# A change to a kernel

A Trainium2 kernel in Tile for eight cores. Each change is traced through the code before it is run; then its result is given, and at the end why.

## The inputs

From the reference program:

~~~python
D_MODEL = 2048
BATCH = 1
SEQ = 256
DEPTH = 1
DN_HEADS = 16
DN_DK = 128
DN_DV = 128
DN_CONV = 4
DN_CHUNK = 64
DN_QK = DN_HEADS * DN_DK
DN_V = DN_HEADS * DN_DV
DA_HEADS = 16
DA_HEAD_DIM = 64
DA_V_DIM = 2 * DA_HEAD_DIM
DA_QK = DA_HEADS * 2 * DA_HEAD_DIM
DA_V = DA_HEADS * DA_V_DIM
Q_BLOCK = 128
D_FF = -(-8 * D_MODEL // (3 * 256)) * 256
DEEPNORM_ALPHA = (2 * DEPTH) ** 0.25
DEEPNORM_BETA = (8 * DEPTH) ** -0.25
LN_EPS = 1e-5
RMS_EPS = 1e-6
IN_SIZES = (DN_QK, DN_QK, DN_V, DN_V, DN_HEADS, DN_HEADS, DA_QK, DA_QK, DA_V, D_MODEL, D_MODEL)
D_IN = sum(IN_SIZES)
kernel_name = 'hybrid_gdn_diffattn_alibi_deepnorm'
_drawn_inputs = setup_float32
def setup_float32(seed: int = 0) -> dict:
    key = jax.random.key(0)
    ks = jax.random.split(key, 16)
    f32 = jnp.float32
    bounds = _partition_bounds()
    def dense(k, shape, fan_in, gain=1.0):
        return jax.random.normal(k, shape, f32) * (gain * fan_in ** -0.5)
    col_scale = np.ones((D_IN,), np.float32)
    col_scale[bounds[2]:bounds[3]] = DEEPNORM_BETA
    col_scale[bounds[8]:bounds[9]] = DEEPNORM_BETA
    x = jax.random.normal(ks[0], (BATCH, SEQ, D_MODEL), f32)
    w_in = dense(ks[1], (DEPTH, D_MODEL, D_IN), D_MODEL) * jnp.asarray(col_scale)
    conv_w = dense(ks[2], (DEPTH, DN_CONV, 2 * DN_QK + DN_V), DN_CONV)
    a_log = jnp.log(jax.random.uniform(ks[3], (DEPTH, DN_HEADS), f32, 1.0, 16.0))
    dt = jnp.exp(jax.random.uniform(ks[4], (DEPTH, DN_HEADS), f32, math.log(1e-3), math.log(1e-1)))
    dt_bias = dt + jnp.log(-jnp.expm1(-dt))
    dn_norm_w = 1.0 + 0.02 * jax.random.normal(ks[5], (DEPTH, DN_DV), f32)
    da_lambda = 0.1 * jax.random.normal(ks[6], (DEPTH, 4, DA_HEAD_DIM), f32)
    da_norm_w = 1.0 + 0.02 * jax.random.normal(ks[7], (DEPTH, DA_V_DIM), f32)
    w_branch_a = dense(ks[8], (DEPTH, DN_V, D_MODEL), DN_V, DEEPNORM_BETA)
    w_branch_b = dense(ks[9], (DEPTH, DA_V, D_MODEL), DA_V, DEEPNORM_BETA)
    w_out = dense(ks[10], (DEPTH, D_MODEL, D_MODEL), D_MODEL, DEEPNORM_BETA)
    ln_g = 1.0 + 0.02 * jax.random.normal(ks[11], (DEPTH, 2, D_MODEL), f32)
    ln_b = 0.02 * jax.random.normal(ks[12], (DEPTH, 2, D_MODEL), f32)
    w_gate = dense(ks[13], (DEPTH, D_MODEL, D_FF), D_MODEL, DEEPNORM_BETA)
    w_up = dense(ks[14], (DEPTH, D_MODEL, D_FF), D_MODEL, DEEPNORM_BETA)
    w_down = dense(ks[15], (DEPTH, D_FF, D_MODEL), D_FF, DEEPNORM_BETA)
    return {'x': x, 'w_in': w_in, 'conv_w': conv_w, 'a_log': a_log, 'dt_bias': dt_bias,
            'dn_norm_w': dn_norm_w, 'da_lambda': da_lambda, 'da_norm_w': da_norm_w,
            'w_branch_a': w_branch_a, 'w_branch_b': w_branch_b, 'w_out': w_out,
            'ln_g': ln_g, 'ln_b': ln_b, 'w_gate': w_gate, 'w_up': w_up, 'w_down': w_down}
def setup_float32(seed=0):
    import zlib
    import numpy as np
    out = dict(_drawn_inputs(seed))
    spreads = {}
    factors = {'a_log': 3.048, 'dn_norm_w': 8.0, 'da_lambda': 3.354, 'da_norm_w': 8.0}
    for name, (base, spread) in spreads.items():
        noise = np.random.default_rng([zlib.crc32(name.encode()), seed]).standard_normal(out[name].shape)
        drawn = base * np.exp(spread * noise) if base else spread * noise
        out[name] = __import__('jax').numpy.asarray(drawn.astype(out[name].dtype))
    for name, factor in factors.items():
        out[name] = (out[name] * factor).astype(out[name].dtype)
    return out
def setup_inputs():
    return {k: jnp.asarray(v).astype(jnp.bfloat16) for k, v in setup_float32(0).items()}
~~~

## The kernel

This version passes the check below. Parts that the changes do not touch are left out, as marked.

~~~python
import ml_dtypes
import numpy as np
import concourse.bass as bass
from concourse import mybir
F32 = mybir.dt.float32
BF = mybir.dt.bfloat16
AF = mybir.ActivationFunctionType
OP = mybir.AluOpType
AX = mybir.AxisListType
ALPHA = 2.0 ** 0.25
RMS_EPS = 1e-6
LN_EPS = 1e-5
SQS = (128 * RMS_EPS * 2.0 ** 13) ** 0.5
SYNC = mybir.DependencyInfo(mybir.DependencyClass.Sync, mybir.DependencyReason.DATA)
ALL = ("core_a", "core_b", "hbm")
DQ, DK, DV, DZ, DB, DA_, AQ, AK, AV, GA, GB = (
    0, 2048, 4096, 6144, 8192, 8208, 8224, 10272, 12320, 14368, 16416)
def input_shard_spec():
    return {
        "a_log": (None, ALL),
        "dt_bias": (None, ALL),
        "w_branch_a": (None, None, ALL),
        "w_branch_b": (None, None, ALL),
        "w_out": (None, None, ALL),
        "w_gate": (None, None, ALL),
        "w_up": (None, None, ALL),
        "w_down": (None, ALL, None),
    }
def _consts():
    i = np.arange(128)
    same = (i[:, None] // 64) == (i[None, :] // 64)
    le = i[:, None] <= i[None, :]
    c = {}
    c["ident"] = np.eye(128)
    c["sup"] = (i[:, None] > i[None, :]) & same
    c["tri"] = le & same
    c["tri64"] = (i[:, None] % 64) <= np.arange(64)[None, :]
    c["id64"] = (i[:, None] % 64) == np.arange(64)[None, :]
    c["big"] = np.where((i[:, None] % 64) > np.arange(64)[None, :], 1e30, 0.0)
    c["ones"] = np.ones((128, 128))
    c["onesi"] = np.full((128, 1), 1.0 / 128)
    c["oneq"] = np.full((128, 1), 2.0 ** -13)
    sel = np.zeros((128, 32))
    sel[i, i % 16] = 0.5
    c["sel"] = sel
    c["ch"] = np.stack([i < 64, i >= 64], 1)
    off, parts, n = {}, [], 0
    for k, v in c.items():
        off[k] = (n, v.shape[1])
        parts.append(v.astype(np.float32))
        n += v.shape[1]
    bfp = np.concatenate(parts, 1).astype(ml_dtypes.bfloat16)
    k = np.arange(256)
    dist = (128 + i)[:, None] - k[None, :]
    base = np.where(dist >= 0, -dist, -1e30).astype(np.float32)
    m4 = ((i[:, None] % 32) == (i[None, :] % 32)).astype(np.float32) * 0.25
    fp = np.concatenate([base, m4], 1).astype(np.float32)
    h = np.arange(1, 17, dtype=np.float64)
    slopes = (2.0 ** (-8.0 * h / 16)).astype(np.float32).reshape(8, 2)
    return off, bfp, fp, slopes
class Plan:
    def __init__(self):
        self.free = {"P": 0.0, "V": 0.0, "S": 0.0, "G": 0.0}
        self.ev, self.chains, self.cur, self.held = {}, [], None, {}
    def add(self, pri, gen, scope=None):
        self.chains.append({"pri": pri, "gen": gen, "t": 0.0, "last": None, "ev": [], "lock": None, "scope": scope})
    def op(self, eng, cost):
        c = self.cur
        if c is None:
            return
        start = max(self.free[eng], c["t"] + (0.2 if c["last"] not in (None, eng) else 0.0))
        self.free[eng] = c["t"] = start + cost
        c["last"] = eng
    def done(self, name, lag=0.0):
        self.ev[name] = (self.cur["t"] if self.cur else 0.0) + lag
    def side(self):
        return _Side(self)
    def release(self, name):
        self.held[name] -= 1
    def ready(self, c):
        if any(e not in self.ev for e in c["ev"]):
            return None
        if c["lock"] and self.held.get(c["lock"][0], 0) >= c["lock"][1]:
            return None
        t = c["t"] + (0.2 if c["last"] not in (None, "P") else 0.0)
        return max([t] + [self.ev[e] for e in c["ev"]])
# ... lines 87 to 127 left out
    def __init__(self, plan):
        self.p = plan
    def __enter__(self):
        self.save = (self.p.cur["t"], self.p.cur["last"])
    def __exit__(self, *a):
        self.p.cur["t"], self.p.cur["last"] = self.save
class Eng:
    def __init__(self, real, key, plan):
        self._a = (real, key, plan)
    def __getattr__(self, name):
        real, key, plan = self._a
# ... lines 139 to 163 left out
def kernel(tc, ins, outs):
    nc = tc.nc
    plan = Plan()
    V, S, G, T = (Eng(e, k, plan) for e, k in ((nc.vector, "V"), (nc.scalar, "S"), (nc.gpsimd, "G"), (nc.tensor, "P")))
# ... lines 168 to 170 left out
    sl_d = nc.inline_tensor(slopes, name="sl_tab")
    pidv = nc.vector.partition_id()
    ET = mybir.EngineType
    with tc.sbuf_pool(name="sb", bufs=1) as sb, tc.psum_pool(name="ps", bufs=1) as pp:
        def t_(name, shape, dt=BF, tag=None, bufs=1):
            if tag is None:
                return sb.tile(shape, dt, name=name)
            return sb.tile(shape, dt, name=name, tag=tag, bufs=bufs)
        def d_(name, shape, dt=BF, tag=None, bufs=1):
            if tag is None:
                return dnp.tile(shape, dt, name=name)
            return dnp.tile(shape, dt, name=name, tag=tag, bufs=bufs)
        late = []
        def l_(name, shape, dt=BF, tag=None, bufs=1):
            if tag is None:
                return late[0].tile(shape, dt, name=name)
            return late[0].tile(shape, dt, name=name, tag=tag, bufs=bufs)
        cnt = [0]
        def ps(tag, shape, dt=F32):
            cnt[0] += 1
            return pp.tile(shape, dt, name=f"{tag}_{cnt[0]}", tag=tag, bufs={"acc": 2, "op": 2, "dn": 4}[tag])
        og = [[t_(f"og{b}{t}", [128, 16, 128]) for t in range(2)] for b in range(2)]
        mg = [t_(f"mg{t}", [128, 16, 128]) for t in range(2)]
        yg = og[0]
        sg = [t_(f"sg{t}", [128, 8, 2], F32) for t in range(2)]
        dg = [a[:].rearrange("p a b -> p (a b)") for a in og[1]]
        fg = [a[:].rearrange("p (j a) b -> p j (a b)", j=4) for a in mg]
        groups = [list(range(8))]
        shared = [a[:] for a in (*og[0], *og[1], *mg, *sg)]
        clock = [1.2]
        loads = []
        def ld(out, in_, us, name=None, eng=None, gap=0):
            d = (eng or nc.sync).dma_start(out=out, in_=in_)
            if gap and len(loads) >= gap:
                tc.add_manual_dep(d.ins, loads[-gap].ins.name, SYNC, reason="pace weight loads")
            loads.append(d)
            clock[0] += us
            if name:
                plan.ev[name] = clock[0] + 2.1
        cb = t_("cb", list(bfp.shape))
        C = {k: cb[:, o:o + n] for k, (o, n) in off.items()}
        dn_scope = tc.sbuf_pool(name="dnp", bufs=1)
        dnp = dn_scope.__enter__()
        xr = dnp.tile([128, 2, 2048], BF, name="xr", tag="x8", bufs=1)
        xv = ins["x"][0].rearrange("(t p) c -> p t c", p=128)
        win = ins["w_in"][0].rearrange("(k p) c -> p k c", p=128)
        wqkv = t_("wqkv", [128, 3, 16, 256], tag="W1")
        wmid = {"k": wqkv[:, 0], "v": wqkv[:, 1], "q": wqkv[:, 2]}
        ald = t_("ald", [128, 4])
        ld(cb[:, 0:128], cb_d[:, 0:128], 0.2, eng=nc.scalar)
        ld(ald[:, 0:2], ins["a_log"][0, :].partition_broadcast(128), 0.05)
        ld(ald[:, 2:4], ins["dt_bias"][0, :].partition_broadcast(128), 0.05)
        for j in range(4):
            ld(xr[:, :, 512 * j:512 * j + 512], xv[:, :, 512 * j:512 * j + 512], 0.8, f"x{j}", nc.sync if j % 2 else nc.scalar)
        pid = nc.sync.partition_id()
        def wcol(o):
            return bass.ds(pid * 256 + o, 256)
        wba = t_("wba", [128, 16, 32])
        cw4 = t_("cw4", [4, 3, 256])
        nhalf = t_("nhalf", [128, 4], F32)
# ... lines 231 to 233 left out
        cf = t_("cf", list(fp.shape), F32)
# ... lines 235 to 238 left out
        wda = t_("wda", [128, 3, 16, 256], tag="W2")
        for i_, nm in enumerate(("aq", "ak", "av")):
            wmid[nm] = wda[:, i_]
        for nm in ("z", "ga", "gb"):
            wmid[nm] = t_("w" + nm, [128, 16, 256])
        for nm, o, q in (("k", DK, 4), ("v", DV, 4), ("aq", AQ, 4), ("ak", AK, 2), ("q", DQ, 4), ("z", DZ, 2), ("av", AV, 2), ("ga", GA, 2), ("gb", GB, 2)):
            for j in range(q):
                ks = slice(16 // q * j, 16 // q * (j + 1))
                ld(wmid[nm][:, ks, :], win[:, ks, wcol(o)], 3.18 / q, f"w{nm}{j}")
            if nm == "k":
                ld(wba[:], win[:, :, DB:DB + 32], 0.9, "wba")
                ld(cb[:, 128:], cb_d[:, 128:], 0.5, "cb")
            if nm == "aq":
                ld(cf[:], cf_d[:, :], 0.6)
                ld(slp[:], sl_d[bass.ds(pid, 1), :].partition_broadcast(128), 0.05, "cf")
                ld(nw[:, 0:1], ins["dn_norm_w"][0, :].unsqueeze(1), 0.05)
                ld(nw[:, 1:2], ins["da_norm_w"][0, :].unsqueeze(1), 0.05)
                ld(lmb[:], ins["da_lambda"][0].rearrange("a d -> d a"), 0.1)
                ld(lnr[0:16, :], ins["ln_g"][0, 0, :].rearrange("(k p) -> k p", p=128), 0.02)
                ld(lnr[16:32, :], ins["ln_b"][0, 0, :].rearrange("(k p) -> k p", p=128), 0.02, "small")
        for nm in ("w_branch_a", "w_branch_b", "w_out"):
            w = wmid[nm] = t_(nm, [128, 16, 256])
            v = ins[nm][0].rearrange("(k p) c -> p k c", p=128)
            for j in range(2):
                ks = slice(8 * j, 8 * j + 8)
                ld(w[:, ks, :], v[:, ks, :], 1.59, f"{nm}{j}", gap=3)
        lg = t_("lg", [128, 512])
        lb = t_("lb", [128, 512])
        with tc.collective(replica_groups=groups, shared_outs=shared, sems=16) as cc, \
                tc.manual_schedule(engines={ET.PE, ET.DVE, ET.Activation, ET.Pool}):
            sem = iter(cc.sems)
            def gather(name, dst, src, pattern, how="repeat", us=3.4):
                s = next(sem)
                inc = cc.remote_dma_broadcast_einops(dst, src, remote_sem=s, **{how: pattern})
                cc.wait_inc(s, inc, acquire=[dst])
                plan.done(name, us)
            xT = t_("xT", [128, 16, 256])
            xown = t_("xown", [128, 2, 256], F32)
            U = [slice(0, 64), slice(64, 128)]
# ... lines 278 to 280 left out
            dg_ = d_("dgc", [128, 6, 4, 128])
            sil = d_("sil", [128, 6, 256])
            QKD = d_("QKD", [128, 4, 128])
            hbs = {nm: d_(f"hb{nm}", [128, 2, 260]) for nm in "qkv"}
            for nm in "kvq":
                G.memset(hbs[nm][:, :, 0:4], 0.0)
            G.memset(QKD[:], 0.0)
            S.activation(ea[:, 0:2], ald[:, 0:2], AF.Exp)
            S.activation(ea[:, 2:4], ea[:, 0:2], AF.Softplus)
            warm = d_("warm", [128, 512])
            V.memset(warm[:], 0.0)
            wps_ = ps("dn", [128, 512])
            for _ in range(7):
                T.matmul(wps_[:], warm[:, 0:128], warm[:], start=True, stop=True)
            def setup():
                for j in range(4):
                    yield f"x{j}"
                    for kk in range(2):
                        p = ps("dn", [128, 2, 2, 128], BF)
                        for a in range(2):
                            k = 4 * j + 2 * kk + a
                            for t in range(2):
                                T.transpose(p[:, a, t, :], xr[:, t, 128 * k:128 * k + 128], C["ident"])
                        k = 4 * j + 2 * kk
                        with plan.side():
                            (V.tensor_copy if kk else S.copy)(xT[:, k:k + 2, :].rearrange("p a (t f) -> p a t f", t=2), p[:])
                            plan.done(f"xT{j}")
                plan.done("xT", 0.7)
            def convw():
                yield ["cw4", "xT0"]
                cwp = ps("dn", [128, 6, 4], BF)
                for s_ in range(3):
                    for h in range(2):
                        T.transpose(cwp[:, 2 * s_ + h, :], cw4[:, s_, 128 * h:128 * h + 128], C["ident"][0:4, 0:4])
                V.tensor_copy(cw[:], cwp[:])
                yield "xT"
                V.tensor_scalar(xown[:], xT[:, bass.ds(pidv * 2, 2), :], ALPHA, None, OP.mult)
                for s_ in (1, 2, 0):
                    for h in range(2):
                        i_ = 2 * s_ + h
                        V.tensor_tensor(dg_[:, i_], C["ident"].unsqueeze(1).to_broadcast([128, 4, 128]), cw[:, i_, :].unsqueeze(2).to_broadcast([128, 4, 128]), OP.mult)
                    plan.done(f"dgc{s_}")
                    if s_ == 1:
# ... lines 324 to 326 left out
                        plan.done("w4", 0.2)
            def block(nm, p, rows, evs, ts_=slice(0, 256)):
                w = wmid[nm]
                n = 0
                per = len(evs)
                for k0 in range(0, 16, 16 // per):
                    yield evs[k0 * per // 16]
                    for k in range(k0, k0 + 16 // per):
                        for h in range(2):
                            T.matmul(p[:, h, :], w[:, k, 128 * h:128 * h + 128], rows[:, k, ts_], start=(k == 0 and h == 0), stop=(k == 15), skip_group_check=True)
                            n += 1
                            if n % (4 if p.shape[2] == 128 else 2) == 0 and n < 32:
                                yield None
# ... lines 340 to 353 left out
                cp_ = ps("dn", [128, 2, 256])
# ... lines 355 to 368 left out
            EGB = d_("EGB", [128, 2, 4, 64])
            def decay():
                yield ["w4", "xT"]
                bap = ps("dn", [128, 2, 4])
# ... lines 373 to 394 left out
                dtp = ps("dn", [128, 4, 64])
# ... lines 396 to 398 left out
                    T.matmul(dtp[U[u]], C["ident"][U[u], U[u]], C["big"][U[u]].unsqueeze(1).to_broadcast([64, 4, 64]), start=False, stop=True, skip_group_check=True, tile_position=(64 * u, 64 * u))
# ... lines 400 to 403 left out
                gsp = ps("dn", [128, 16])
# ... lines 405 to 410 left out
            def decayq():
                yield ["silq", "egs"]
                gbp = [ps("dn", [128, 4, 64]) for u in range(2)]
                for u in range(2):
                    for i_ in range(2):
                        T.matmul(gbp[u][:], C["ones"][U[u], :], Rhl[U[u], i_], start=i_ == 0, stop=i_ == 1, tile_position=(64 * u, 0))
                for u in range(2):
                    S.activation(EGB[:, u], gbp[u][:], AF.Exp, scale=-1.0)
                plan.done("EGB")
            def kslice(h, n):
                return sil[:, 2 + h, 64 * n:64 * n + 64]
            def tile8(fn):
                for b in range(4):
                    for u in range(2):
                        fn(b, U[u], u)
            def prod(l_, r_):
                p = ps("dn", [128, 4, 64])
                tile8(lambda b, q, u: T.matmul(p[q, b, :], l_[q, b, :], r_[q, b, :], start=b == 0, stop=True, skip_group_check=True, tile_position=(64 * u, 64 * u)))
                return p
            ks_ = d_("ks_", [128, 3, 4], F32)
# ... lines 431 to 433 left out
            kt = d_("kt", [128, 4, 128])
            vt = d_("vt", [128, 4, 128])
            wT = d_("wT", [128, 2, 4, 64])
            xvn = d_("xvn", [128, 4, 128], F32)
            vn = d_("vn", [128, 4, 128])
            bias = d_("bias", [128, 2, 256], F32)
            Sst = [None] + [d_(f"S{n}", [128, 2, 128]) for n in (1, 2, 3)]
            def delta():
                yield ["silk", "DTs"]
                sqk = d_("sqk", [128, 2, 256])
                S.activation(sqk[:], sil[:, 2:4, :], AF.Square)
                yield None
                ksp = ps("dn", [128, 4])
                for t in range(2):
                    for h in range(2):
                        T.matmul(ksp[:, 2 * t + h:2 * t + h + 1], sqk[:, h, 128 * t:128 * t + 128], C["ones"][:, 0:1], start=(t + h == 0), stop=True, skip_group_check=True)
                kkp = ps("dn", [128, 4, 64])
                for t in range(2):
                    for h in range(2):
                        for u in range(2):
                            kk = kslice(h, 2 * t + u)
                            T.matmul(kkp[U[u], 2 * t + h, :], kk, kk, start=(t + h == 0), stop=True, skip_group_check=True, tile_position=(0, 64 * u))
                V.tensor_scalar(ks_[:, 0, :], ksp[:], 4 * RMS_EPS, None, OP.add)
                V.reciprocal(kab[:], ks_[:, 0, :])
                V.tensor_tensor(kab[:], kab[:], nbeta[:].rearrange("p t h -> p (t h)"), OP.mult)
                DTb = d_("DTb", [128, 4, 64])
                V.tensor_tensor(DTb[:], DTs[:], kab[:].unsqueeze(2).to_broadcast([128, 4, 64]), OP.mult)
                NT = d_("NT0", [128, 4, 64], tag="NT", bufs=2)
                V.tensor_tensor(NT[:], kkp[:], DTb[:], OP.mult)
                with plan.side():
                    V.tensor_scalar(hbr[:], kab[:], -0.5, None, OP.mult)
                    G.tensor_tensor(out=ks_[:, 1, :], in0=ks_[:, 0, :], in1=nhalf[:], op=OP.pow)
                    G.tensor_tensor(ks_[:, 2, :], ks_[:, 0, :], ks_[:, 1, :], OP.mult)
                    plan.done("rk")
                yield None
                npp = ps("dn", [128, 4, 64], BF)
                tile8(lambda b, q, u: T.transpose(npp[q, b, :], NT[q, b, :], C["ident"][q, q], tile_position=(64 * u, 64 * u)))
                N = d_("N0", [128, 4, 64], tag="N", bufs=3)
                S.copy(N[:], npp[:])
                XT = d_("XT0", [128, 4, 64], tag="XT", bufs=2)
# ... lines 474 to 476 left out
                for lv in range(1, 7):
# ... lines 478 to 483 left out
                    if lv < 6:
                        N = d_(f"N{lv}", [128, 4, 64], tag="N", bufs=3)
                        with plan.side():
                            S.copy(N[:], n2[:])
                        if lv < 5:
                            NT = d_(f"NT{lv}", [128, 4, 64], tag="NT", bufs=2)
                            V.tensor_copy(NT[:], n2t[:])
                    if lv > 1:
# ... lines 492 to 497 left out
                        XT = XTn
                    yield None
                yield ["kg", "vt"]
                up = ps("dn", [128, 4, 128])
# ... lines 502 to 504 left out
                    wp = ps("dn", [128, 4, 64])
# ... lines 506 to 519 left out
                        wsp = ps("dn", [128, 2, 128])
# ... lines 521 to 528 left out
                        sp_ = ps("dn", [128, 2, 128])
# ... lines 530 to 540 left out
                kp = ps("dn", [128, 4, 128], BF)
# ... lines 542 to 553 left out
            def vtok():
                yield ["silv", "rk"]
                vp = ps("dn", [128, 4, 128], BF)
                for t in range(2):
                    for h in range(2):
                        T.transpose(vp[:, 2 * t + h, :], sil[:, 4 + h, 128 * t:128 * t + 128], C["ident"])
                for b in range(4):
                    S.activation(vt[:, b, :], vp[:, b, :], AF.Copy, scale=ks_[:, 2, b:b + 1])
                plan.done("vt")
# ... lines 563 to 568 left out
                qkp = ps("dn", [128, 4, 64])
# ... lines 570 to 609 left out
            def gate(nm, t):
                yield [f"w{nm}0", "xT"]
                yield ("acc", 2)
                ts_ = slice(128 * t, 128 * t + 128)
                p = ps("acc", [128, 2, 128])
                yield from block(nm, p, xT, [f"w{nm}0", f"w{nm}1"], ts_)
                o = gates[nm]
                if nm == "z":
                    tt = d_(f"tz{t}", [128, 2, 128])
                    S.activation(tt[:], p[:], AF.Tanh, scale=0.5)
                    V.scalar_tensor_tensor(o[:, :, ts_], tt[:], 1.0, p[:], OP.add, OP.mult)
                else:
                    S.activation(o[:, :, ts_], p[:], AF.Tanh, scale=0.5)
                plan.release("acc")
                plan.done(f"{nm}{t}_")
# ... lines 625 to 638 left out
                lnp = ps("dn", [128, 32], BF)
# ... lines 640 to 642 left out
                lmp = ps("dn", [128, 2])
# ... lines 644 to 653 left out
                mp = ps("dn", [128, 2])
# ... lines 655 to 664 left out
                    V.tensor_scalar(dd[:, h, :], C["ident"], rc[:, 1, h:h + 1], None, OP.mult)
                yield None
                rp = ps("dn", [128, 2, 128])
# ... lines 668 to 677 left out
            def dn_out(t):
                yield [f"vn{2 * t + 1}", f"S{2 * t + 1}", "qd", f"z{t}_", "small_"]
                yield ("op", 2)
                op_ = ps("op", [128, 2, 128])
                for h in range(2):
                    T.matmul(op_[:, h, :], vn[:, 2 * t + h, :], QKD[:, 2 * t + h, :], start=(h == 0), stop=False, skip_group_check=True)
                    for n in (2 * t, 2 * t + 1):
                        if n == 0:
                            continue
                        o = 64 * (n % 2)
                        T.matmul(op_[:, h, o:o + 64], Sst[n][:, h, :], qd[:, h, 64 * n:64 * n + 64], start=False, stop=True, skip_group_check=True)
                yield from rms(op_, 0, t)
            def diff(t):
# ... lines 691 to 694 left out
                    def x8v(*shape):
                        n = int(np.prod(shape))
                        v = x8[:, pos[0]:pos[0] + n]
                        pos[0] += n
                        return v.rearrange("p (a b c) -> p a b c" if len(shape) == 3 else "p (a b) -> p a b", **dict(zip("abc", shape)))
# ... lines 700 to 703 left out
                W = 128 * (t + 1)
# ... lines 705 to 707 left out
                    sc = ps("dn", [128, 2, W])
# ... lines 709 to 728 left out
                ptp = ps("dn", [128, 2, t + 1, 128], BF)
# ... lines 730 to 742 left out
            def load_ab():
                yield "mainq"
                wA = sb.tile([128, 2, 16, 384], BF, name="wA", tag="W1", bufs=1)
                gv, uv = (ins[nm][0].rearrange("(k p) c -> p k c", p=128) for nm in ("w_gate", "w_up"))
                qs_ = [slice(4 * q, 4 * q + 4) for q in range(4)]
                for ks in qs_:
                    ld(wA[:, 0, ks, :], gv[:, ks, 0:384], 1.2, gap=3)
                    ld(wA[:, 1, ks, :], uv[:, ks, 0:384], 1.2, gap=3)
                yield "av"
                wB = sb.tile([128, 16, 640], BF, name="wB", tag="W2", bufs=1)
                for ks in qs_:
                    ld(wB[:, ks, 0:320], gv[:, ks, 384:704], 1.0, gap=2)
                    ld(wB[:, ks, 384:640], uv[:, ks, 384:640], 0.8, gap=2)
                for ks in (slice(0, 8), slice(8, 16)):
                    ld(wB[:, ks, 320:384], uv[:, ks, 640:704], 0.73, gap=2)
                wAB.extend((wA, wB))
                plan.done("wAB")
            def open_late():
                dn_scope.__exit__(None, None, None)
                scope = tc.sbuf_pool(name="late", bufs=1, reuse_waits="tile")
                late.append(scope.__enter__())
                late.append(scope)
                wd = l_("wd", [128, 6, 2048])
                late.append(wd)
                V.memset(wd[64:128, 5, :], 0.0)
                for t in range(2):
                    hT = l_(f"hT{t}", [128, 6, 128])
                    V.memset(hT[64:128, 5, :], 0.0)
                    hTs.append(hT)
                    xs = l_(f"xs{t}", [128, 16, 32])
                    V.memset(xs[:, :, 16:32], 0.0)
                    xss.append(xs)
                    xns.append(l_(f"xn{t}", [128, 16, 128]))
                plan.ev["late"] = max(plan.free.values())
            def load_wd():
                yield ["late", "sent_y0"]
                wd = late[2]
                first = len(loads)
                for j in range(6):
                    n = 128 if j < 5 else 64
                    for o in (0, 1024):
                        ld(wd[0:n, j, o:o + 1024], ins["w_down"][0][128 * j:128 * j + n, o:o + 1024], 0.8, gap=2)
                for d in loads[first:first + 2]:
                    tc.add_manual_dep(d.ins, trig["y0"].ins.name, SYNC, reason="exchange first")
                for j in range(4):
                    ld(lg[32 * j:32 * j + 32, :], ins["ln_g"][0, 1, 512 * j:512 * j + 512].partition_broadcast(32), 0.1, gap=2)
                    ld(lb[32 * j:32 * j + 32, :], ins["ln_b"][0, 1, 512 * j:512 * j + 512].partition_broadcast(32), 0.1, gap=2)
                plan.done("wd", 14.0)
            trig = {}
            hTs, xss, xns = [], [], []
            def merge(t):
                ts_ = slice(128 * t, 128 * t + 128)
                mm = [None, None]
                order = ((1, "w_branch_b", tgb, "gb"), (0, "w_branch_a", tga, "ga"))
                for br, nm, tg, gn in order:
                    yield [f"og{br}{t}", f"{gn}{t}_"]
                    yield ("acc", 2)
                    p = ps("acc", [128, 2, 128])
                    yield from block(nm, p, og[br][t], [f"{nm}0", f"{nm}1"], slice(0, 128))
                    m_ = t_(f"m{br}{t}", [128, 2, 128], F32, tag="mm", bufs=4)
                    V.scalar_tensor_tensor(m_[:], tg[:, :, ts_], 1.0, p[:], OP.add, OP.mult)
                    plan.release("acc")
                    mm[br] = m_
                mb = t_(f"mb{t}", [128, 2, 128], tag="mb", bufs=2)
                V.tensor_tensor(mb[:], mm[0][:], mm[1][:], OP.add)
                gather(f"mg{t}", mg[t][:], mb[:], "R p h f -> S p (R h) f")
                yield f"mg{t}"
                yield ("acc", 2)
                p = ps("acc", [128, 2, 128])
                yield from block("w_out", p, mg[t], ["w_out0", "w_out1"], slice(0, 128))
                yb = t_(f"yb{t}", [128, 2, 128], tag="yb", bufs=2)
                V.scalar_tensor_tensor(yb[:], p[:], 0.5, xown[:, :, ts_], OP.mult, OP.add)
                plan.release("acc")
                s1 = next(sem)
                inc = cc.remote_dma_broadcast_einops(yg[t][:], yb[:], remote_sem=s1, repeat="R p h f -> S p (R h) f")
                plan.done(f"yy{t}", 3.4)
                trig[f"y{t}"] = cc.last_trigger
                plan.done(f"sent_y{t}")
                ysq = t_(f"ysq{t}", [128, 2, 128], tag="ysq", bufs=1)
                S.activation(ysq[:], yb[:], AF.Square)
                yield None
                stp = ps("dn", [128, 2])
                for i_, src in enumerate((yb, ysq)):
                    for c in range(2):
                        T.matmul(stp[:, i_:i_ + 1], src[:, c, :], C["ones"][:, 0:1], start=(i_ == 0 and c == 0), stop=c == 1, skip_group_check=True)
                st = t_(f"st{t}", [128, 2], F32)
                V.tensor_scalar(st[:], stp[:], 1.0 / 2048, None, OP.mult)
                inc += cc.remote_dma_broadcast_einops(sg[t][:], st[:], remote_sem=s1, repeat="R p s -> S p R s")
                cc.wait_inc(s1, inc, acquire=[yg[t][:], sg[t][:]])
                plan.done(f"y{t}", 2.2)
            def ln1(t):
                yield [f"y{t}", f"yy{t}", "late"]
                mv = l_(f"mv{t}", [128, 4], F32)
                V.tensor_reduce(mv[:, 0:2], sg[t][:].rearrange("p r s -> p s r"), AX.X, OP.add)
                dd = l_(f"dd{t}", [128, 2, 128])
                V.scalar_tensor_tensor(mv[:, 2:3], mv[:, 0:1], mv[:, 0:1], mv[:, 1:2], OP.mult, OP.subtract)
                V.tensor_scalar(mv[:, 2:3], mv[:, 2:3], -1.0, LN_EPS, OP.mult, OP.add)
                V.tensor_scalar(dd[:, 0, :], C["ident"], mv[:, 0:1], None, OP.mult)
                G.tensor_tensor(out=mv[:, 3:4], in0=mv[:, 2:3], in1=nhalf[:, 0:1], op=OP.pow)
                yield None
                V.tensor_scalar(dd[:, 1, :], C["ident"], mv[:, 3:4], None, OP.mult)
                yield None
                bp = ps("dn", [128, 2, 128])
                T.matmul(bp[:], C["ones"], dd[:], start=True, stop=True)
                bc = l_(f"bc{t}", [128, 2, 128])
                S.copy(bc[:], bp[:])
                xn = xns[t]
                for q in range(4):
                    if q:
                        yield None
                    qs = slice(4 * q, 4 * q + 4)
                    yv = yg[t][:, qs, :]
                    V.tensor_tensor(yv, yv, bc[:, 0:1, :].to_broadcast([128, 4, 128]), OP.subtract)
                    V.tensor_tensor(yv, yv, bc[:, 1:2, :].to_broadcast([128, 4, 128]), OP.mult)
                    for k in range(4 * q, 4 * q + 4):
                        with plan.side():
                            if k % 4 == 1:
                                V.tensor_scalar(xn[:, k, :], yg[t][:, k, :], lnc[:, k:k + 1], lnc[:, 16 + k:17 + k], OP.mult, OP.add)
                            elif k % 4 == 2:
                                G.tensor_scalar(xn[:, k, :], yg[t][:, k, :], lnc[:, k:k + 1], lnc[:, 16 + k:17 + k], OP.mult, OP.add)
                            else:
                                S.activation(xn[:, k, :], yg[t][:, k, :], AF.Identity, bias=lnc[:, 16 + k:17 + k], scale=lnc[:, k:k + 1])
                    plan.done(f"xn{t}{q}", 0.8)
                plan.cur["t"] += 1.0
                yield None
                V.tensor_scalar(xss[t][:, :, 0:16], xn[:, :, bass.ds(pidv * 16, 16)], ALPHA, None, OP.mult)
            def ffn(t):
                yield [f"xn{t}0", "wAB"]
                wA, wB = wAB
                xn = xns[t]
                hT = hTs[t]
                for cp in range(3):
                    tag = ("op", "acc")[cp % 2]
                    yield (tag, 2)
                    p = ps(tag, [128, 2, 2, 128])
                    order = [(ci, i_, k) for ci in range(2) for i_ in range(1 if cp == 2 and ci else 2) for k in range(16)]
                    if cp == 0:
                        order.sort(key=lambda e: e[2])
                    for n, (ci, i_, k) in enumerate(order):
                        if cp == 0 and n % 16 == 0:
                            yield f"xn{t}{n // 16}"
                        c = 2 * cp + ci
                        if c < 3:
                            lw = wA[:, i_, k, 128 * c:128 * c + 128]
                        elif c < 5:
                            lw = wB[:, k, 384 * i_ + 128 * c - 384:384 * i_ + 128 * c - 256]
                        else:
                            lw = wB[:, k, 256:384]
                        T.matmul(p[:, ci, i_, :], lw, xn[:, k, :], start=n == 0, stop=k == 15, skip_group_check=True)
                        if n % 4 == 3 and n + 1 < len(order):
                            yield None
                    tt = l_(f"ft{t}{cp}", [128, 2, 128], tag="ft", bufs=2)
                    gg = l_(f"fgg{t}{cp}", [128, 2, 128], F32, tag="fgg", bufs=2)
                    S.activation(tt[:], p[:, :, 0, :], AF.Tanh, scale=0.5)
                    V.scalar_tensor_tensor(gg[:], tt[:], 1.0, p[:, :, 0, :], OP.add, OP.mult)
                    if cp < 2:
                        V.tensor_tensor(hT[:, 2 * cp:2 * cp + 2, :], gg[:], p[:, :, 1, :], OP.mult)
                    else:
                        V.tensor_tensor(hT[:, 4, :], gg[:, 0, :], p[:, 0, 1, :], OP.mult)
                        V.tensor_tensor(hT[0:64, 5, :], gg[0:64, 1, :], p[64:128, 1, 0, :], OP.mult)
                    plan.release(tag)
                    if cp < 2:
                        plan.cur["t"] = plan.free["P"]
                plan.done(f"h{t}")
            def down(t):
                yield [f"h{t}", "wd"]
                ds_ = l_(f"ds{t}", [128, 2048])
                wd = late[2]
                for j in range(4):
                    p = ps("dn", [128, 512])
                    for c in range(6):
                        T.matmul(p[:], hTs[t][:, c, :], wd[:, c, 512 * j:512 * j + 512], start=c == 0, stop=c == 5)
                        if c % 2 == 1 and c < 5:
                            plan.cur["t"] = plan.free["P"]
                    o = 512 * j
                    with plan.side():
                        S.copy(ds_[:, o:o + 256], p[:, 0:256])
                    with plan.side():
                        V.tensor_copy(ds_[:, o + 256:o + 512], p[:, 256:512])
                        if j % 2:
                            hs = slice(1024 * (j // 2), 1024 * (j // 2) + 1024)
                            gather(f"dg{t}{j // 2}", dg[t][:, hs], ds_[:, hs], "R (S p) f -> S (R p) f", "rearrange", 2.8)
                    yield None
            def final(t):
                yield f"h{t}" if t else "dg00"
                yield ("op", 2)
                fp_ = ps("op", [128, 512])
                xs = xss[t]
                for j in range(4):
                    for i_ in range(4):
                        T.matmul(fp_[32 * j:32 * j + 32, 128 * i_:128 * i_ + 128], xs[:, 4 * j + i_, :], C["ident"], start=i_ == 0, stop=False, skip_group_check=True, tile_position=(0, 32 * j))
                for hf in range(2):
                    yield f"dg{t}{hf}"
                    for j in (2 * hf, 2 * hf + 1):
                        T.matmul(fp_[32 * j:32 * j + 32, :], C["sel"], dg[t][:, 512 * j:512 * j + 512], start=False, stop=True, skip_group_check=True, tile_position=(0, 32 * j))
                b6 = l_(f"b6{t}", [128, 6], F32)
                V.bn_stats(b6[:], fp_[:])
                mv = l_(f"fmv{t}", [128, 2], F32)
                V.bn_aggr(mv[:], b6[:])
                V.scalar_tensor_tensor(mv[:, 1:2], mv[:, 0:1], mv[:, 0:1], mv[:, 1:2], OP.mult, OP.add)
                yield None
                tp = ps("dn", [128, 2])
                T.matmul(tp[:], cf[:, 256:384], mv[:], start=True, stop=True)
                ms = l_(f"fms{t}", [128, 4], F32)
                V.tensor_copy(ms[:, 0:2], tp[:])
                V.scalar_tensor_tensor(ms[:, 2:3], ms[:, 0:1], ms[:, 0:1], ms[:, 1:2], OP.mult, OP.subtract)
                V.tensor_scalar(ms[:, 2:3], ms[:, 2:3], -1.0, LN_EPS, OP.mult, OP.add)
                G.tensor_tensor(out=ms[:, 3:4], in0=ms[:, 2:3], in1=nhalf[:, 0:1], op=OP.pow)
                f0 = l_(f"f0{t}", [128, 512], F32, tag="f0")
                V.scalar_tensor_tensor(f0[:], fp_[:], ms[:, 0:1], lg[:], OP.subtract, OP.mult)
                plan.release("op")
                f1 = l_(f"f1{t}", [128, 512])
                V.scalar_tensor_tensor(f1[:], f0[:], ms[:, 3:4], lb[:], OP.mult, OP.add)
                yield None
                for hf in range(2):
                    s1 = next(sem)
                    inc = 0
                    js = slice(2 * hf, 2 * hf + 2)
                    for j in (2 * hf, 2 * hf + 1):
                        inc += cc.remote_dma_broadcast_einops(fg[t][:, j, :], f1[32 * j:32 * j + 16, :], remote_sem=s1, repeat="R t f -> S (R t) f")
                    cc.wait_inc(s1, inc, acquire=[fg[t][:, js, :]])
                    nc.sync.dma_start(out=outs[0][0][128 * t:128 * t + 128, 1024 * hf:1024 * hf + 1024], in_=fg[t][:, js, :].rearrange("p j f -> p (j f)"))
            def start(f, *a):
                def g():
                    yield None
                    yield from f(*a)
                return g()
            for pri, gen, scope in (
                (0, setup(), "dn"), (1, convw(), "dn"), (2, decay(), "dn"), (2, delta(), "dn"),
                (10, start(conv, 1, "k", 1.5), "dn"), (11, start(conv, 2, "v", 4), "dn"), (14, start(conv, 0, "q", 4), "dn"),
                (4.4, decayq(), "dn"), (3, ktok(), "dn"), (3.5, vtok(), "dn"), (4.5, qside(), "dn"), (6, small(), "dn"),
                (12, proj("aq"), "dn"), (13, proj("ak"), "dn"), (16, proj("av"), "dn"), (15, gate("z", 0), "dn"),
                (3, dn_out(0), "dn"), (5, diff(0), "dn"), (6, diff(1), "dn"), (4, dn_out(1), "dn"),
                (17, gate("ga", 0), "late0"), (18, gate("gb", 0), "late0"), (19, gate("z", 1), "dn"),
                (21, gate("ga", 1), "late0"), (20, gate("gb", 1), "late0"),
                (-1, load_ab(), None), (-1, load_wd(), None), (6.5, merge(0), None), (6.6, merge(1), None),
                (2, ln1(0), None), (3, ln1(1), None), (7, ffn(0), None), (9, ffn(1), None), (8, down(0), None), (10, down(1), None),
                (1, final(0), None), (1, final(1), None),
            ):
                plan.add(pri, gen, scope)
            plan.run([("dn", open_late)])
            late[1].__exit__(None, None, None)
~~~

## The check

Each version is built for the chip and then run in the instruction-level simulator with its race detector on. The run must end, and the outputs must be finite and agree with the reference within bounds. A version can fail by a data race, a semaphore race, a deadlock, NaN or inf, wrong values, a read of memory that it has not written, or a refusal by the build. The simulator fills memory that was never written with NaN and refuses most reads of bytes that still belong to an earlier tile. Tile gives a tile its slot at its first write; tiles of one tag take their slots in the order in which the code first writes them, while other ready work may be reordered; a deadlock over slots is found when the kernel is built.

## Change 1, to the kernel above

~~~diff
--- before.py
+++ after.py
@@ -24,7 +24,7 @@
         "w_out": (None, None, ALL),
         "w_gate": (None, None, ALL),
         "w_up": (None, None, ALL),
-        "w_down": (None, ALL, None),
+        "w_down": (None, None, ALL),
     }
 def _consts():
     i = np.arange(128)
@@ -189,14 +189,15 @@
         def ps(tag, shape, dt=F32):
             cnt[0] += 1
             return pp.tile(shape, dt, name=f"{tag}_{cnt[0]}", tag=tag, bufs={"acc": 2, "op": 2, "dn": 4}[tag])
-        og = [[t_(f"og{b}{t}", [128, 16, 128]) for t in range(2)] for b in range(2)]
+        fy = [t_(f"fy{t}", [128, 8 * 268]) for t in range(2)]
+        og = [[a[:, 0:2048].rearrange("p (a b) -> p a b", a=16) for a in fy], [t_(f"og1{t}", [128, 16, 128]) for t in range(2)]]
         mg = [t_(f"mg{t}", [128, 16, 128]) for t in range(2)]
+        hx = [t_(f"hx{t}", [128, 16, 128]) for t in range(2)]
         yg = og[0]
         sg = [t_(f"sg{t}", [128, 8, 2], F32) for t in range(2)]
-        dg = [a[:].rearrange("p a b -> p (a b)") for a in og[1]]
-        fg = [a[:].rearrange("p (j a) b -> p j (a b)", j=4) for a in mg]
+        hg = [[a[t][:].rearrange("p (r c) b -> p r c b", c=2) for a in (og[1], mg, hx)] for t in range(2)]
         groups = [list(range(8))]
-        shared = [a[:] for a in (*og[0], *og[1], *mg, *sg)]
+        shared = [a[:] for a in (*fy, *og[1], *mg, *hx, *sg)]
         clock = [1.2]
         loads = []
         def ld(out, in_, us, name=None, eng=None, gap=0):
@@ -262,8 +263,6 @@
             for j in range(2):
                 ks = slice(8 * j, 8 * j + 8)
                 ld(w[:, ks, :], v[:, ks, :], 1.59, f"{nm}{j}", gap=3)
-        lg = t_("lg", [128, 512])
-        lb = t_("lb", [128, 512])
         with tc.collective(replica_groups=groups, shared_outs=shared, sems=16) as cc, \
                 tc.manual_schedule(engines={ET.PE, ET.DVE, ET.Activation, ET.Pool}):
             sem = iter(cc.sems)
@@ -287,7 +286,7 @@
             G.memset(QKD[:], 0.0)
             S.activation(ea[:, 0:2], ald[:, 0:2], AF.Exp)
             S.activation(ea[:, 2:4], ea[:, 0:2], AF.Softplus)
-            warm = d_("warm", [128, 512])
+            warm = d_("warm", [128, 512], tag="th", bufs=2)
             V.memset(warm[:], 0.0)
             wps_ = ps("dn", [128, 512])
             for _ in range(7):
@@ -440,7 +439,7 @@
             Sst = [None] + [d_(f"S{n}", [128, 2, 128]) for n in (1, 2, 3)]
             def delta():
                 yield ["silk", "DTs"]
-                sqk = d_("sqk", [128, 2, 256])
+                sqk = d_("sqk", [128, 2, 256], tag="orr", bufs=2)
                 S.activation(sqk[:], sil[:, 2:4, :], AF.Square)
                 yield None
                 ksp = ps("dn", [128, 4])
@@ -762,32 +761,32 @@
                 scope = tc.sbuf_pool(name="late", bufs=1, reuse_waits="tile")
                 late.append(scope.__enter__())
                 late.append(scope)
-                wd = l_("wd", [128, 6, 2048])
+                wd = l_("wd", [128, 6, 8, 256])
                 late.append(wd)
-                V.memset(wd[64:128, 5, :], 0.0)
+                late.append(l_("lg", [128, 2048]))
+                late.append(l_("lb", [128, 2048]))
                 for t in range(2):
                     hT = l_(f"hT{t}", [128, 6, 128])
                     V.memset(hT[64:128, 5, :], 0.0)
                     hTs.append(hT)
-                    xs = l_(f"xs{t}", [128, 16, 32])
-                    V.memset(xs[:, :, 16:32], 0.0)
-                    xss.append(xs)
+                    xss.append(l_(f"xs{t}", [128, 2, 128]))
                     xns.append(l_(f"xn{t}", [128, 16, 128]))
                 plan.ev["late"] = max(plan.free.values())
             def load_wd():
                 yield ["late", "sent_y0"]
                 wd = late[2]
                 first = len(loads)
+                wv = ins["w_down"][0].rearrange("(r f) n -> r f n", r=8)
                 for j in range(6):
                     n = 128 if j < 5 else 64
-                    for o in (0, 1024):
-                        ld(wd[0:n, j, o:o + 1024], ins["w_down"][0][128 * j:128 * j + n, o:o + 1024], 0.8, gap=2)
+                    for r in (0, 4):
+                        ld(wd[0:n, j, r:r + 4, :], wv[r:r + 4, 128 * j:128 * j + n, :].rearrange("r p n -> p r n"), 0.8, gap=2)
                 for d in loads[first:first + 2]:
                     tc.add_manual_dep(d.ins, trig["y0"].ins.name, SYNC, reason="exchange first")
-                for j in range(4):
-                    ld(lg[32 * j:32 * j + 32, :], ins["ln_g"][0, 1, 512 * j:512 * j + 512].partition_broadcast(32), 0.1, gap=2)
-                    ld(lb[32 * j:32 * j + 32, :], ins["ln_b"][0, 1, 512 * j:512 * j + 512].partition_broadcast(32), 0.1, gap=2)
-                plan.done("wd", 14.0)
+                for o in (0, 1024):
+                    ld(late[3][:, o:o + 1024], ins["ln_g"][0, 1, o:o + 1024].partition_broadcast(128), 0.8, gap=2)
+                    ld(late[4][:, o:o + 1024], ins["ln_b"][0, 1, o:o + 1024].partition_broadcast(128), 0.8, gap=2)
+                plan.done("wd", 12.0)
             trig = {}
             hTs, xss, xns = [], [], []
             def merge(t):
@@ -865,7 +864,8 @@
                     plan.done(f"xn{t}{q}", 0.8)
                 plan.cur["t"] += 1.0
                 yield None
-                V.tensor_scalar(xss[t][:, :, 0:16], xn[:, :, bass.ds(pidv * 16, 16)], ALPHA, None, OP.mult)
+                V.tensor_scalar(xss[t][:], xn[:, bass.ds(pidv * 2, 2), :], 2.0 * ALPHA, None, OP.mult)
+                plan.done(f"xs{t}")
             def ffn(t):
                 yield [f"xn{t}0", "wAB"]
                 wA, wB = wAB
@@ -901,67 +901,52 @@
                         V.tensor_tensor(hT[:, 4, :], gg[:, 0, :], p[:, 0, 1, :], OP.mult)
                         V.tensor_tensor(hT[0:64, 5, :], gg[0:64, 1, :], p[64:128, 1, 0, :], OP.mult)
                     plan.release(tag)
+                    gather(f"h{t}{cp}", hg[t][cp], hT[:, 2 * cp:2 * cp + 2, :], "R p c f -> S p R c f")
                     if cp < 2:
                         plan.cur["t"] = plan.free["P"]
-                plan.done(f"h{t}")
             def down(t):
-                yield [f"h{t}", "wd"]
-                ds_ = l_(f"ds{t}", [128, 2048])
+                yield [f"xs{t}", "wd"]
+                yield ("op", 2)
                 wd = late[2]
-                for j in range(4):
-                    p = ps("dn", [128, 512])
-                    for c in range(6):
-                        T.matmul(p[:], hTs[t][:, c, :], wd[:, c, 512 * j:512 * j + 512], start=c == 0, stop=c == 5)
-                        if c % 2 == 1 and c < 5:
-                            plan.cur["t"] = plan.free["P"]
-                    o = 512 * j
+                p = ps("op", [128, 256])
+                for i_ in range(2):
+                    T.matmul(p[:, 128 * i_:128 * i_ + 128], xss[t][:, i_, :], C["ident"], start=i_ == 0, stop=False, skip_group_check=True)
+                for cp in range(3):
+                    yield f"h{t}{cp}"
+                    for r in range(8):
+                        for ci in range(2):
+                            n = 64 if cp == 2 and ci else 128
+                            T.matmul(p[:], hg[t][cp][0:n, r, ci, :], wd[0:n, 2 * cp + ci, r, :], start=False, stop=cp == 2, skip_group_check=True)
+                        if r % 2 and r < 7:
+                            yield None
+                yb = l_(f"fyb{t}", [128, 268])
+                with plan.side():
+                    V.bn_stats(yb[:, 256:268].bitcast(F32), p[:])
+                S.copy(yb[:, 0:256], p[:])
+                plan.release("op")
+                fv = fy[t][:].rearrange("p (r f) -> p r f", r=8)
+                gather(f"f{t}", fv, yb[:], "R p f -> S p R f")
+            def final(t):
+                yield f"f{t}"
+                fv = fy[t][:].rearrange("p (r f) -> p r f", r=8)
+                mv = l_(f"fmv{t}", [128, 4], F32)
+                V.bn_aggr(mv[:, 0:2], fv[:, :, 256:268].bitcast(F32))
+                V.tensor_scalar(mv[:, 1:2], mv[:, 1:2], 4 * LN_EPS, None, OP.add)
+                G.tensor_tensor(out=mv[:, 2:3], in0=mv[:, 1:2], in1=nhalf[:, 0:1], op=OP.pow)
+                V.scalar_tensor_tensor(mv[:, 3:4], mv[:, 0:1], -1.0, mv[:, 2:3], OP.mult, OP.mult)
+                u = l_(f"fu{t}", [128, 4, 512], tag="fu", bufs=1)
+                for q in range(4):
+                    uq = u[:, q, :]
+                    u2 = uq.rearrange("p (a b) -> p a b", a=2)
                     with plan.side():
-                        S.copy(ds_[:, o:o + 256], p[:, 0:256])
-                    with plan.side():
-                        V.tensor_copy(ds_[:, o + 256:o + 512], p[:, 256:512])
-                        if j % 2:
-                            hs = slice(1024 * (j // 2), 1024 * (j // 2) + 1024)
-                            gather(f"dg{t}{j // 2}", dg[t][:, hs], ds_[:, hs], "R (S p) f -> S (R p) f", "rearrange", 2.8)
-                    yield None
-            def final(t):
-                yield f"h{t}" if t else "dg00"
-                yield ("op", 2)
-                fp_ = ps("op", [128, 512])
-                xs = xss[t]
-                for j in range(4):
-                    for i_ in range(4):
-                        T.matmul(fp_[32 * j:32 * j + 32, 128 * i_:128 * i_ + 128], xs[:, 4 * j + i_, :], C["ident"], start=i_ == 0, stop=False, skip_group_check=True, tile_position=(0, 32 * j))
-                for hf in range(2):
-                    yield f"dg{t}{hf}"
-                    for j in (2 * hf, 2 * hf + 1):
-                        T.matmul(fp_[32 * j:32 * j + 32, :], C["sel"], dg[t][:, 512 * j:512 * j + 512], start=False, stop=True, skip_group_check=True, tile_position=(0, 32 * j))
-                b6 = l_(f"b6{t}", [128, 6], F32)
-                V.bn_stats(b6[:], fp_[:])
-                mv = l_(f"fmv{t}", [128, 2], F32)
-                V.bn_aggr(mv[:], b6[:])
-                V.scalar_tensor_tensor(mv[:, 1:2], mv[:, 0:1], mv[:, 0:1], mv[:, 1:2], OP.mult, OP.add)
-                yield None
-                tp = ps("dn", [128, 2])
-                T.matmul(tp[:], cf[:, 256:384], mv[:], start=True, stop=True)
-                ms = l_(f"fms{t}", [128, 4], F32)
-                V.tensor_copy(ms[:, 0:2], tp[:])
-                V.scalar_tensor_tensor(ms[:, 2:3], ms[:, 0:1], ms[:, 0:1], ms[:, 1:2], OP.mult, OP.subtract)
-                V.tensor_scalar(ms[:, 2:3], ms[:, 2:3], -1.0, LN_EPS, OP.mult, OP.add)
-                G.tensor_tensor(out=ms[:, 3:4], in0=ms[:, 2:3], in1=nhalf[:, 0:1], op=OP.pow)
-                f0 = l_(f"f0{t}", [128, 512], F32, tag="f0")
-                V.scalar_tensor_tensor(f0[:], fp_[:], ms[:, 0:1], lg[:], OP.subtract, OP.mult)
-                plan.release("op")
-                f1 = l_(f"f1{t}", [128, 512])
-                V.scalar_tensor_tensor(f1[:], f0[:], ms[:, 3:4], lb[:], OP.mult, OP.add)
-                yield None
-                for hf in range(2):
-                    s1 = next(sem)
-                    inc = 0
-                    js = slice(2 * hf, 2 * hf + 2)
-                    for j in (2 * hf, 2 * hf + 1):
-                        inc += cc.remote_dma_broadcast_einops(fg[t][:, j, :], f1[32 * j:32 * j + 16, :], remote_sem=s1, repeat="R t f -> S (R t) f")
-                    cc.wait_inc(s1, inc, acquire=[fg[t][:, js, :]])
-                    nc.sync.dma_start(out=outs[0][0][128 * t:128 * t + 128, 1024 * hf:1024 * hf + 1024], in_=fg[t][:, js, :].rearrange("p j f -> p (j f)"))
+                        yq = fv[:, 2 * q:2 * q + 2, 0:256]
+                        if q % 2:
+                            S.activation(u2, yq, AF.Identity, bias=mv[:, 3:4], scale=mv[:, 2:3])
+                        else:
+                            V.tensor_scalar(u2, yq, mv[:, 0:1], mv[:, 2:3], OP.subtract, OP.mult)
+                        V.tensor_tensor(uq, uq, late[3][:, 512 * q:512 * q + 512], OP.mult)
+                        V.tensor_tensor(uq, uq, late[4][:, 512 * q:512 * q + 512], OP.add)
+                        nc.sync.dma_start(out=outs[0][0][128 * t:128 * t + 128, 512 * q:512 * q + 512], in_=uq)
             def start(f, *a):
                 def g():
                     yield None
@@ -976,7 +961,7 @@
                 (17, gate("ga", 0), "late0"), (18, gate("gb", 0), "late0"), (19, gate("z", 1), "dn"),
                 (21, gate("ga", 1), "late0"), (20, gate("gb", 1), "late0"),
                 (-1, load_ab(), None), (-1, load_wd(), None), (6.5, merge(0), None), (6.6, merge(1), None),
-                (2, ln1(0), None), (3, ln1(1), None), (7, ffn(0), None), (9, ffn(1), None), (8, down(0), None), (10, down(1), None),
+                (2, ln1(0), None), (3, ln1(1), None), (7, ffn(0), None), (8, ffn(1), None), (9, down(0), None), (10, down(1), None),
                 (1, final(0), None), (1, final(1), None),
             ):
                 plan.add(pri, gen, scope)
~~~

### Trace

1. The diff, in order.
 - `w_down` is sharded on its last axis, so each core holds [5632, 256].
 - `fy[t]` [128, 2144] replaces og[0][t]; og[0] and `yg` become views of columns 0:2048. `hx[t]` is new. `hg[t]` views og[1][t], mg[t], hx[t] as [128, 8, 2, 128]. `dg` and `fg` go.
 - The persistent lg and lb go. `warm` joins tag "th", `sqk` tag "orr".
 - `open_late`: wd is [128, 6, 8, 256], lg and lb are [128, 2048] late tiles, xs is [128, 2, 128]; three memsets go.
 - `load_wd` has new slices. `ln1` makes the own-column residual.
 - `ffn` gathers each pair of hidden chunks. `down` accumulates [128, 256] in "op" and gathers `fy`. `final` normalises locally. ffn(1) and down(0) swap priority.

2. Do the new shapes cover the weights? D_FF is 5632, and 5632/8 = 704 = 5·128 + 64. `wv` is [8, 704, 256]. Trip j=0, r=0 loads ranks 0..3, rows 0:128, into `wd[0:128, 0, 0:4, :]`; j=2 loads rows 256:384; j=5, r=4 loads rows 640:704 of ranks 4..7 into 64 partitions. `down` uses `n = 64 if cp == 2 and ci else 128`, so wd[64:128, 5] is never read and its missing memset does no harm. hT[64:128, 5] is still zeroed, and the gather sends it, so no unwritten source byte is sent.

3. Is the arithmetic right? `gg` is (tanh(g/2)+1)·g, twice silu, so hT carries factor 2. The residual is `2.0 * ALPHA` times xn. PSUM holds twice the true pre-norm value, its variance is four times larger, and `4 * LN_EPS` matches. xss has features on partitions, so `xss.T @ ident` gives [token, feature]; chunks `pidv * 2` and the next are the core's own 256 columns. Receive slot R sits at columns 256R of the result. In `final`, q=0 takes ranks 0,1 and columns 0:512; q=3 takes ranks 6,7 and columns 1536:2048. The Activation bias is -mean·rstd, which agrees with the Vector form.

4. Does the accumulation in `p` survive? It is 256 fp32, 1 KiB in one bank. The i_=0 matmul has start=True; i_=1 has start=False on columns 128:256. The Trainium skill's PSUM page states that first_mm clears bits over the whole bank and that a later matmul overwrites where the bit is clear. Thus i_=1 overwrites, and the 8·2·3 = 48 products add. The 64-row contractions still write all 128 output partitions.

5. Do the packed statistics fit? `yb[:, 256:268]` is 24 bytes, six fp32, at byte 512. In fy the rank pitch is 536 bytes, a multiple of 4, so `fv[:, :, 256:268].bitcast(F32)` is aligned, [128, 8, 6] at pitch 134 words. Six values per 256-column group are what bn_stats wrote for its single group before; bn_aggr now combines eight groups of equal count. Bytes 0:512 come from `S.copy` and 512:536 from `V.bn_stats`, so the source is wholly written. Both read one PSUM bank from two engines; Tile serializes a same-bank pair. The transfer moves bf16 bits without arithmetic, so statistic halves that look like NaN are not evaluated as bf16 by any printed instruction.

6. Can a peer overwrite og[1][t] or mg[t] while this core reads them? A peer sends `h{t}0` after ffn(t), whose xn needs `cc.wait_inc(s1, inc, acquire=[yg..., sg...])`. That count includes this core's yb and st. yb follows the w_out matmuls reading mg[t], which follow the mg gather and so the og[1][t] matmuls. All reads precede the send that permits the overwrite. hx has no earlier reader. Closed.

7. Can a peer's f{t} reach fy while yg is being normalised? The sender's down needs h{t}0 from all eight cores, and this core's h{t}0 follows cp=0 matmuls over k=0..15, hence every xn chunk, hence every read and in-place write of yg[t]. Columns 2048:2144 have no other user. Ordered.

8. Semaphores: 16 exist. The old printed users were mg 2, y 2, dg 4 and final 4, which is 12. The new ones are mg 2, y 2, h 6 and f 2, also 12. Each is used for one exchange; the left-out users take the same share as before.

9. Can the "op" lock deadlock? down(t) holds one of two "op" slots while waiting for h{t}2, and ffn(t) needs "op" for cp=2. The bad state is down(0) and down(1) both holding before ffn(0) takes cp=2. down(1) needs xs1, after the second exchange and ln1(1). ffn(0) has priority 7 and, after each pair, `plan.cur["t"] = plan.free["P"]`, so it resumes almost at once. Once ffn(0) has cp=2, down(0) can finish and free a slot for ffn(1). wd is forecast 12 us after sent_y0, later than most of ffn(0)'s start. The choice in `run` is left out, so this remains a small risk, not a finding. Across cores, each wait follows its own send in one common order.

10. Late tiles: `late` holds pool, scope, wd, lg, lb at indices 0..4, as `late[2]`, `late[3]`, `late[4]` require. wd and lg get their first write from DMA after "late", and `reuse_waits="tile"` covers dn memory. `u` has one buffer; final(0) issues all its writes and output DMAs without a yield, so final(1) waits only on earlier work. `warm` and `sqk` are written and consumed at once, so each frees its shared slot. The other users of "th" and "orr" are left out.

11. Space: the main pool gains 384 + 8192 - 2048 = 6528 bytes; dn loses up to 2048, a net 4480 there. Late gains lg and lb 8192, fyb 1072, fu 4096, and loses ds 8192, xs 1024, f0 2048, f1 2048, about even before small tiles. The absolute total cannot be formed.

12. Operands: GpSimd touches only SBUF mv and nhalf. bn_stats writes fp32 to SBUF from one PSUM input. Activation takes [128, 1] fp32 bias and scale. These are legal.

13. Weighing: no printed line yields a certain fault. The riskiest access is the peers' write of fy over yg, closed by down's wait on every core's `h{t}0`. Residual risks are the lock order in `run`, space, and the builder's acceptance of the bitcast views. A pass is forecast.

Verdict before the run: it passes the check (chance of passing: 73 in 100).

### Result

The version produced NaN or inf.

~~~text
concourse.bass_interp.WorkerFailure: Worker process crashed during simulation: 1 (exit code 1), 2 (exit code 1), 4 (exit code 1), 5 (exit code 1), 7 (exit code 1)
Worker 1 raised bass_rust.NonfiniteError: fyb0_2112 has 1 nan elements, 0.002915111940298507%
(The other workers' errors are in this exception's `raised`, and on stderr.)
~~~

## Trying a fix

The message says that `fyb0_2112` holds one NaN element, 0.002915% of it. One in 128·268 = 34304 is that figure, so the whole of `yb` was judged as bf16. `V.bn_stats` writes six fp32 values through `yb[:, 256:268].bitcast(F32)`, and `gather(f"f{t}", fv, yb[:], ...)` reads the same bytes as twelve bf16 elements. The low half of an fp32 mean or variance term is arbitrary; where its bits 7 to 14 are all ones, bf16 reads NaN or inf though the statistic is finite. Step 5 dismissed this. The packed `yb` is the fault. A repair can send the statistics in their own dtype. A separate fp32 tile and receive buffer, counted on the same semaphore as `st` and `sg` already are, supplies that without a cast or bitcast across the transfer. No other transfer packs fp32 so.

~~~diff
--- before.py
+++ after.py
@@ -190,5 +190,6 @@
             cnt[0] += 1
             return pp.tile(shape, dt, name=f"{tag}_{cnt[0]}", tag=tag, bufs={"acc": 2, "op": 2, "dn": 4}[tag])
-        fy = [t_(f"fy{t}", [128, 8 * 268]) for t in range(2)]
+        fy = [t_(f"fy{t}", [128, 2048]) for t in range(2)]
+        fs = [t_(f"fs{t}", [128, 8, 6], F32) for t in range(2)]
         og = [[a[:, 0:2048].rearrange("p (a b) -> p a b", a=16) for a in fy], [t_(f"og1{t}", [128, 16, 128]) for t in range(2)]]
         mg = [t_(f"mg{t}", [128, 16, 128]) for t in range(2)]
@@ -198,5 +199,5 @@
         hg = [[a[t][:].rearrange("p (r c) b -> p r c b", c=2) for a in (og[1], mg, hx)] for t in range(2)]
         groups = [list(range(8))]
-        shared = [a[:] for a in (*fy, *og[1], *mg, *hx, *sg)]
+        shared = [a[:] for a in (*fy, *og[1], *mg, *hx, *sg, *fs)]
         clock = [1.2]
         loads = []
@@ -920,16 +921,21 @@
                         if r % 2 and r < 7:
                             yield None
-                yb = l_(f"fyb{t}", [128, 268])
+                yb = l_(f"fyb{t}", [128, 256])
+                fst = l_(f"fst{t}", [128, 6], F32)
                 with plan.side():
-                    V.bn_stats(yb[:, 256:268].bitcast(F32), p[:])
-                S.copy(yb[:, 0:256], p[:])
+                    V.bn_stats(fst[:], p[:])
+                S.copy(yb[:], p[:])
                 plan.release("op")
                 fv = fy[t][:].rearrange("p (r f) -> p r f", r=8)
-                gather(f"f{t}", fv, yb[:], "R p f -> S p R f")
+                s1 = next(sem)
+                inc = cc.remote_dma_broadcast_einops(fv, yb[:], remote_sem=s1, repeat="R p f -> S p R f")
+                inc += cc.remote_dma_broadcast_einops(fs[t][:], fst[:], remote_sem=s1, repeat="R p s -> S p R s")
+                cc.wait_inc(s1, inc, acquire=[fv, fs[t][:]])
+                plan.done(f"f{t}", 3.4)
             def final(t):
                 yield f"f{t}"
                 fv = fy[t][:].rearrange("p (r f) -> p r f", r=8)
                 mv = l_(f"fmv{t}", [128, 4], F32)
-                V.bn_aggr(mv[:, 0:2], fv[:, :, 256:268].bitcast(F32))
+                V.bn_aggr(mv[:, 0:2], fs[t][:])
                 V.tensor_scalar(mv[:, 1:2], mv[:, 1:2], 4 * LN_EPS, None, OP.add)
                 G.tensor_tensor(out=mv[:, 2:3], in0=mv[:, 1:2], in1=nhalf[:, 0:1], op=OP.pow)
@@ -940,5 +946,5 @@
                     u2 = uq.rearrange("p (a b) -> p a b", a=2)
                     with plan.side():
-                        yq = fv[:, 2 * q:2 * q + 2, 0:256]
+                        yq = fv[:, 2 * q:2 * q + 2, :]
                         if q % 2:
                             S.activation(u2, yq, AF.Identity, bias=mv[:, 3:4], scale=mv[:, 2:3])
~~~

Every transfer now carries elements of its tile's own dtype, so finite statistics stay finite. One semaphore collects both counts before `fy` or `fs` is read, and the number of semaphores is unchanged. `fs` has no earlier reader. Its 192 bytes per tile match what `fy` loses, apart from padding. New risk is small: two more broadcasts. The main risk is a second fault in the new tail that the stop at `fyb0` hid, such as a race or wrong values. Chance of passing: 82 in 100.

The patched version passed the check.

The run confirms that the check accepts the statistics sent as fp32; it was not made on a chip. Both versions deliver the same values, so the patch removes only what the check objected to. It gives up the one-transfer packing for one more broadcast per tile. "No other transfer packs fp32 so" holds for the printed transfers; for left-out ones it is a guess.

## Why change 1 failed

The deciding rule comes from the message and the passing run together: finiteness is judged in the dtype in which a buffer is accessed, and a transfer's source counts as such an access: the broadcast is the only printed instruction that reads the whole of `yb`, and the message's percentage counts all of its 34304 bf16 elements. Before the change, `b6` was fp32 and never left its core, and the exchanged `st` and `sg` were fp32 at both ends.

On a chip the copy would move the same bits unharmed, and only the checker objects.

The trace in hindsight. Step 5 went wrong. It reached the exact place and closed it with "statistic halves that look like NaN are not evaluated as bf16 by any printed instruction". It assumed that only arithmetic is checked. The stated check lists "NaN or inf" without limiting it to arithmetic results, so a transfer operand can count. Six words on each of 128 partitions give 768 low halves per tile. If the low bits of a word are spread evenly, about one in 256 has an all-ones exponent, so about three such halves per tile, or 48 over two tiles and eight cores, were to be expected, fewer if some of the six words have zero low bits.

Step 13 carried the bitcast only as a doubt about "the builder's acceptance of the bitcast views"; the failing version reached the simulator, so the builder had accepted them. Step 13's "no printed line yields a certain fault" rested on step 5 and falls with it. The counts in steps 4 and 8 hold on recount. The lock-order doubt of step 9 is not a fault in the patched version, which keeps the lock lines and passes.

To carry over. When fp32 results are packed by bitcast into a bf16 tile and then sent as bf16, check the dtype in which the transfer reads the tile: this simulator judges finiteness in that dtype, and the low half of a finite fp32 word can be a bf16 NaN or inf.
